# A change to a kernel

A Trainium2 kernel in Tile. Each change is traced through the code before it is run; then its result is given, and at the end why.

## The inputs

From the reference program:

~~~python
D_MODEL = 1024
BATCH = 1
SEQ = 512
DEPTH = 1
GRID_W = 64
CTX_LEN = 256
GLA_HEADS = 4
GLA_DK = 64
GLA_DV = 128
GLA_KEY = GLA_HEADS * GLA_DK
GLA_VAL = GLA_HEADS * GLA_DV
GLA_RANK = 16
GLA_CHUNK = 64
GATE_NORMALIZER = 16.0
POOL_WINDOWS = (2, 4, 8, 16)
POOL_GROUPS = 4
POOL_CH = 128
POOL_WIDTH = POOL_GROUPS * POOL_CH
N_BRANCHES = 2
N_EXPERTS = 16
D_EXPERT = 1024
EC_CAPACITY = 2
EPS = 1e-6
CTX_COLS = (GLA_KEY, GLA_VAL, GLA_RANK, GLA_RANK)
N_CTX_COLS = GLA_KEY + GLA_VAL + 2 * GLA_RANK
ALL_COLS = (N_CTX_COLS, GLA_KEY, GLA_VAL, POOL_WIDTH, N_BRANCHES * D_MODEL)
D_IN = N_CTX_COLS + GLA_KEY + GLA_VAL + POOL_WIDTH + N_BRANCHES * D_MODEL
DEPTH_2 = 2
HEAD_DIM = 64
ROPE_THETA = 10000.0
NORM_EPS = 1e-6
QUERY_BLOCK = 128
N_MEM = 256
SWA_HEADS = 8
SWA_KV_HEADS = 2
SWA_WINDOW = 128
NSA_HEADS = 8
NSA_KV_GROUPS = 2
NSA_CMP_BLOCK = 32
NSA_CMP_STRIDE = 16
NSA_SEL_BLOCK = 64
NSA_N_SEL = 16
NSA_WINDOW = 512
NSA_FORCE_BONUS = 1e4
MLA_HEADS = 8
N_BRANCH = 3
def setup_inputs(seed=0):
    out = dict(first_inputs(seed))
    for name, value in second_inputs(seed + 1).items():
        if name != "x":
            out[name + "_2"] = value
    return out
def setup_inputs(seed=0):
    import zlib
    import numpy as np
    out = dict(_drawn_inputs(seed))
    spreads = {}
    factors = {'ctx': 2.72,
     'c_ctx': 3.761,
     'norm1_g': 6.382,
     'norm2_g': 7.023,
     'b_decay': 6.935,
     'gla_norm_g': 8.0,
     'swa_sinks_2': 5.187,
     'nsa_pe_k_2': 8.0,
     'nsa_pe_v_2': 2.712,
     'mla_q_norm_2': 4.65,
     'mla_kv_norm_2': 2.802,
     'norm_xattn_2': 3.425}
    for name, (base, spread) in spreads.items():
        noise = np.random.default_rng([zlib.crc32(name.encode()), seed]).standard_normal(out[name].shape)
        drawn = base * np.exp(spread * noise) if base else spread * noise
        out[name] = jnp.asarray(drawn.astype(out[name].dtype))
    for name, factor in factors.items():
        out[name] = (out[name] * factor).astype(out[name].dtype)
    return out
~~~

## The kernel

This version passes the check below. Parts that the changes do not touch are left out, as marked.

~~~python
from contextlib import ExitStack
import concourse.bass as bass
import concourse.tile as tile
from concourse import mybir
F32 = mybir.dt.float32
F32R = mybir.dt.float32r
I32 = mybir.dt.int32
U8 = mybir.dt.uint8
AF = mybir.ActivationFunctionType
ALU = mybir.AluOpType
AX = mybir.AxisListType.X
P = 128
T = 512
NT = 4
CT = 256
D = 1024
ND = 8
EPS = 1e-6
NEG = -1e30
class Kern:
    def __init__(self, tc, a, out):
        self.tc, self.nc, self.a, self.out = tc, tc.nc, a, out
    NG, NF, NP = 10, 3, 8
    def bank(self, tag, bufs):
        return self.psum.tile([P, 512], F32, tag=tag, name=tag, bufs=bufs)
    def hi_lo(self, src, hi, lo, scale=None):
        nc = self.nc
        if scale is None:
            nc.scalar.copy(hi, src)
            nc.vector.tensor_tensor(lo, src, hi.bitcast(F32), op=ALU.subtract)
        else:
            nc.scalar.activation(hi, src, AF.Copy, scale=scale)
# ... lines 33 to 42 stand in the diff
    def piece(self, src, q, t=None):
        if t is None:
            t = self.ring.tile([P, 2, D], F32, tag="pc", name="pc", bufs=self.NP)
        self.nc.sync.dma_start(t, src[q * 256:(q + 1) * 256, :].rearrange("(k p) c -> p k c", p=P))
# ... lines 47 to 58 stand in the diff
        hi, lo = self.wtiles(nk, C)
        self.hi_lo(raw, hi, lo)
        return hi, lo
    def mm3(self, ps, w, x, ks, start=True, stop=True):
# ... lines 63 to 68 left out
    def proj_T(self, ps, w, c, M, x, n0, N, nk, start=True, stop=True, k0=0):
        self.mm3(
            ps,
            tuple((lambda k, t=t: t[:, k, c:c + M]) for t in w),
            tuple((lambda k, t=t: t[:, k, n0:n0 + N]) for t in x),
            [(k, k0 + k) for k in range(nk)], start, stop,
        )
    def proj_tok(self, ps, w, c, C, x, n0, nk, start=True, stop=True, k0=0):
        nc = self.nc
        for k in range(nk):
            xh, xl = (t[:, k0 + k, n0:n0 + P] for t in x)
            wh, wl = (t[:, k, c:c + C] for t in w)
            nc.tensor.matmul(ps, xh, wh, start=start and k == 0, stop=False)
            nc.tensor.matmul(ps, xh, wl, start=False, stop=False)
            nc.tensor.matmul(ps, xl, wh, start=False, stop=stop and k == nk - 1)
    def sq_acc(self, acc, src, first, N):
        nc = self.nc
        if first:
            nc.scalar.activation(acc, src, AF.Square)
            return
        sq = self.sp.tile([P, 512], F32, tag="tm", name="sq", bufs=5)
        nc.scalar.activation(sq[:, :N], src, AF.Square)
        nc.vector.tensor_tensor(acc, acc, sq[:, :N], op=ALU.add)
    def rsqrt(self, v, nt):
        nc = self.nc
        y, w = (self.sp.tile([P, 8], F32, tag="rs", name="rs", bufs=6)[:, :nt] for _ in range(2))
        nc.vector.tensor_scalar(y.bitcast(I32), v.bitcast(I32), 1, None, op0=ALU.logical_shift_right)
        nc.vector.tensor_scalar(y.bitcast(I32), y.bitcast(I32), -1.0, 1597463007.0, op0=ALU.mult, op1=ALU.add)
        for _ in range(3):
# ... lines 98 to 103 left out
        ps = self.bank(self.pst, 2)
# ... lines 105 to 111 left out
        ps = self.bank(self.pst, 2)
# ... lines 113 to 115 left out
    def rstd(self, acc, n, N, dst):
        self.spread(self.inv_rms(acc, n, N // P), N, dst)
    def load_rms(self, src, nt, dst, queue):
        nc, sp = self.nc, self.sp
        tms = []
        s = sp.tile([P, 8], F32, tag="rs", name="rs", bufs=6)[:, :nt]
        for t in range(nt):
            tm = self.cp.tile([P, D], F32, tag=f"tm{nt}", name="tm", bufs=nt)
            queue.dma_start(tm, src[t * P:(t + 1) * P, :])
            sq = self.cp.tile([P, D], F32, tag="tm2", name="sq", bufs=2) if nt == 4 else self.cp.tile([P, D], F32, tag="tm4", name="sq", bufs=4)
            nc.scalar.activation(sq, tm, AF.Square, accum_out=s[:, t:t + 1])
            tms.append(tm)
        nc.vector.tensor_scalar(s, s, 1.0 / D, EPS, op0=ALU.mult, op1=ALU.add)
# ... lines 129 to 134 left out
        for k in range(ND):
            ps = self.bank("t", 2)
            for t in range(nt):
                nc.tensor.transpose(ps[:, t * P:(t + 1) * P], tms[t][:, k * P:(k + 1) * P], self.ident)
            (nc.scalar.copy if k % 2 else nc.vector.tensor_copy)(dst[:, k], ps[:, :nt * P])
    def columns(self, name, parts, pool=None, queue=None):
        nc = self.nc
        n = sum(v.shape[0] // P for v in parts)
        rows = self.tmp("rows")[:, :P]
        cols = (pool or self.cst).tile([P, n], F32, name=name)
        r, offs = 0, []
        for v in parts:
            m = v.shape[0] // P
            (queue or nc.gpsimd).dma_start(rows[r:r + m, :], v.rearrange("(k p) -> k p", p=P))
            offs.append(r)
            r += m
        ps = self.bank(*(("pv", 1) if name in ("cols0", "cols1") else (self.pst, 2)))
        nc.tensor.transpose(ps[:, :n], rows[:n, :], self.ident[:n, :n])
        nc.vector.tensor_copy(cols, ps[:, :n])
        return cols, offs
    def run(self):
        tc, nc, a = self.tc, self.nc, self.a
# ... lines 157 to 168 stand in the diff
        src = self.a[name]
        t = (pool or self.cst).tile(list(src.shape), dt, name=name)
        self.nc.gpsimd.dma_start(t, src)
        return t
    def block1(self):
        tc, nc, a = self.tc, self.nc, self.a
        with tc.tile_pool(name="wp", bufs=1, reuse_waits="tile") as self.wp, tc.tile_pool(name="b1", bufs=1, reuse_waits="tile") as self.sp, tc.tile_pool(name="dr1", bufs=1, space=bass.MemoryType.DRAM) as self.dram:
            self.wps = [self.wp]
            with tc.tile_pool(name="psA", bufs=1, space=bass.MemoryType.PSUM, reuse_waits="tile") as self.psum:
                names = ["ada_b", "norm1_g", "norm2_g", "final_norm_g", "pool_scale", "gla_norm_g"]
                flat = [a[n] if len(a[n].shape) == 1 else a[n][0] for n in names]
                self.cv, _ = self.columns("cols0", [a["c"][0], a["c_ctx"]], queue=nc.sync)
                cols, off = self.columns("cols1", flat)
                self.c1 = {n: cols[:, o:o + v.shape[0] // P] for n, o, v in zip(names, off, flat)}
# ... lines 183 to 189 stand in the diff
        th = sp.tile([P, 2, ND], F32, name="cth")
        cv = self.cv.rearrange("p (i k) -> p i k", i=2)
        nc.scalar.activation(th, cv, AF.Tanh, scale=0.5)
# ... lines 193 to 195 left out
        self.hi_lo(cc, ch[:, 0], ch[:, 1])
        self.ch = ch.rearrange("p z i k -> p (z i) k")
        self.ada01 = self.cst.tile([P, 2, 16], F32, name="ada01")
    def ada_first(self, n):
        nc, sp = self.nc, self.sp
        w = self.a["ada_w"][0]
        ps = self.bank("s", 2)
        for q in range(4):
            if q % 2:
                raw = self.wraw(w, q * 256, 2, n * 512, 512)
            else:
                raw = self.cp.tile([P, 2, 512], F32, tag="aw", name="aw", bufs=3)
                nc.sync.dma_start(raw, w[q * 256:q * 256 + 256, n * 512:n * 512 + 512].rearrange("(k p) c -> p k c", p=P))
            w2 = ()
            if q % 2:
                w2 = self.wtiles(2, 512)
                self.hi_lo(raw, *w2)
            for i in range(2):
# ... lines 214 to 216 left out
                if not w2:
                    nc.tensor.matmul(ps[:4, :], self.ch[:, :, k].bitcast(F32), raw[:, i, :], start=k == 0, stop=False)
        row = self.cp.tile([4, 512], F32, tag="adarow", name="adarow", bufs=1)
        nc.scalar.copy(row, ps[:4, :])
        ps = self.bank("s", 2)
        for m in range(4):
            nc.tensor.transpose(ps[:, 4 * m:4 * m + 4], row[:, m * P:(m + 1) * P], self.ident[:4, :4])
        t = sp.tile([P, 4, 2, 2], F32, tag="adat", name="adat", bufs=2)
        nc.vector.tensor_copy(t, ps[:, 0:16].rearrange("p (m z i) -> p m z i", z=2, i=2))
        c = slice(4 * n, 4 * n + 4)
# ... lines 227 to 233 left out
    def ada_part(self, n, sp):
# ... lines 235 to 238 left out
        acc = sp.tile([P, 512], F32, tag="adaacc", name="adaacc", bufs=1)
        for q in range(4):
            raw = sp.tile([P, 2, 512], F32, tag="aw", name="aw", bufs=3)
# ... lines 242 to 248 left out
        ps = self.bank("t", 2)
# ... lines 250 to 266 left out
    def mixer1(self):
        tc, nc, a, sp = self.tc, self.nc, self.a, self.sp
        hx = tuple(sp.tile([P, ND, T], F32R, name=f"hx{i}") for i in range(2))
        og = tuple(sp.tile([P, 4, T], F32R, tag=f"og{i}", name="og", bufs=1) for i in range(2))
        W = a["w_in"][0]
# ... lines 272 to 274 left out
        with tc.tile_pool(name="gla0", bufs=1, reuse_waits="tile") as gp:
# ... lines 276 to 284 left out
            with tc.tile_pool(name="b1c", bufs=1, side="right", reuse_waits="tile") as cp:
# ... lines 286 to 337 left out
        self.cstb = self.late.enter_context(tc.tile_pool(name="cstb", bufs=1, side="right", reuse_waits="tile"))
        with tc.tile_pool(name="pm", bufs=1, side="right", reuse_waits="tile") as mo:
            pm = tuple(mo.tile([P, 4, T], F32R, name=f"pm{i}") for i in range(2))
            with tc.tile_pool(name="mo", bufs=1, side="right", reuse_waits="tile") as mo:
                y0 = mo.tile([P, ND, T], F32, name="ya")
                self.fill = [lambda f=f: self.after(f) for f in gates[self.NG:]] + [lambda c=c: self.merge(0, c, og, hx, y0) for c in range(ND)]
                with tc.tile_pool(name="plp", bufs=1, reuse_waits="tile") as pp:
# ... lines 345 to 362 left out
        self.mrp = right(self.mr, "mr")
# ... lines 364 to 366 left out
        return self.sp.tile([P, T], F32, tag="gate", name="gate", bufs=3)
# ... lines 368 to 373 left out
        ps = self.bank("mm", 3)
        self.proj_T(ps, w, 0, P, hx, 0, T, ND)
        g = self.gate_tile()
        nc.scalar.activation(g, ps, AF.Tanh, scale=0.5)
# ... lines 378 to 383 left out
        ps = self.bank("mm", 3)
# ... lines 385 to 389 left out
        nc.vector.scalar_tensor_tensor(t, g, 1.0, ps, op0=ALU.add, op1=ALU.mult)
        nc.gpsimd.tensor_tensor(t, t, y0[:, c], op=ALU.add)
        self.hi_lo(t, y[0][:, c], y[1][:, c], scale=0.5)
    def mixer1_out(self, y, xs, ep, freq, mem):
        nc, a = self.nc, self.a
        E, mp = 16, self.mrp
        wr, wr2 = (mp.tile([P, ND, E], F32, name=n) for n in ("wrt", "wr2"))
        nc.gpsimd.dma_start(wr, a["w_router"][0].rearrange("(k p) e -> p k e", p=P))
        nc.vector.tensor_tensor(wr2, wr, self.a2.unsqueeze(2).to_broadcast([P, ND, E]), op=ALU.mult)
        ps = self.bank("t", 2)
# ... lines 400 to 405 left out
        psr = self.bank("pv", 1)
        acc = self.sp.tile([P, 512], F32, tag="acc", name="acc", bufs=1)
        def rows(j):
# ... lines 409 to 438 left out
        ps = self.bank("t", 2)
# ... lines 440 to 452 left out
        ps = self.bank("t", 2)
# ... lines 454 to 476 left out
    def gla(self, gp, hx, kd, vt, la, og):
        nc, a, sp = self.nc, self.a, self.sp
        W = a["w_in"][0]
# ... lines 480 to 487 left out
        for h in range(4):
# ... lines 489 to 505 left out
            for o, n in ((0, NT), (T, 2)):
# ... lines 507 to 514 left out
                B, E, M = big("B", 2)[:, :N], big("E", 2)[:, :N], big("M", 2)[:, :N]
# ... lines 516 to 522 left out
                if o == 0:
# ... lines 524 to 527 left out
                    E = big("E", 2)[:, :N]
                    nc.scalar.activation(E, M, AF.Exp)
                    nc.vector.tensor_tensor(q2, qd, E, op=ALU.mult)
                    E = big("E", 2)[:, :N]
                    nc.scalar.activation(E, M, AF.Exp, scale=-1.0)
                    nc.vector.tensor_tensor(k3, kd[h][:, 0:T], E, op=ALU.mult)
                    M = big("M", 2)[:, :N]
# ... lines 535 to 538 left out
                E = big("E", 2)[:, :N]
# ... lines 540 to 580 left out
            for d in range(2):
                ps = self.bank("s", 2)
                r = slice(64 * d, 64 * d + 64)
                for t in range(NT):
                    tt = slice(t * P, (t + 1) * P)
# ... lines 586 to 596 left out
            th, sg = big("th"), big("sg", 4)
# ... lines 598 to 600 left out
            for t in range(NT):
                tt = slice(t * P, (t + 1) * P)
# ... lines 603 to 608 left out
            acc = sp.tile([P, 512], F32, tag="tm", name="oacc", bufs=5)
# ... lines 610 to 615 left out
    def pool_branch(self, pp, pm):
        nc, a = self.nc, self.a
        rows, cols = self.const("k_prow", pool=pp), self.const("k_pcol", pool=pp)
# ... lines 619 to 656 left out
    def moe(self):
        tc, nc, a, sp = self.tc, self.nc, self.a, self.sp
        E, CAP = 16, 64
        cst = self.cst
        xT = self.xT
        hh = self.hh
        oh = sp.tile([P, NT, E * CAP], F32R, name="oh")
        slot = sp.tile([P, NT, E], F32, name="slot")
        iota = self.const("k_iota", pool=sp)
        def one_hot(g, t):
            nc.vector.tensor_tensor(
                oh[:, t, g * 256:(g + 1) * 256].rearrange("p (e s) -> p e s", s=CAP),
                iota.unsqueeze(1).to_broadcast([P, 4, CAP]),
                slot[:, t, 4 * g:4 * g + 4].unsqueeze(2).to_broadcast([P, 4, CAP]), op=ALU.is_equal)
# ... lines 671 to 673 left out
        self.hi_lo(self.aff, affs[:, :, 0:E], affs[:, :, 32:48])
        with tc.tile_pool(name="moe0", bufs=1, reuse_waits="tile") as mp, tc.tile_pool(name="psB", bufs=1, space=bass.MemoryType.PSUM, reuse_waits="tile") as self.psum:
# ... lines 676 to 685 left out
            for t in range(NT):
                nc.tensor.transpose(ps[:, t * E:(t + 1) * E], aT[:, t * P:(t + 1) * P], self.ident[:E, :E])
# ... lines 688 to 692 left out
            nc.tensor.matmul(ps[:, 64:128], self.ones, mf, start=True, stop=True)
            tot = mp.tile([P, NT, E], F32, name="tot")
            nc.vector.tensor_copy(tot, ps[:, 64:128].rearrange("p (t e) -> p t e", e=E))
            nc.vector.tensor_scalar(slot, ps[:, 0:64].rearrange("p (t e) -> p t e", e=E), 1.0, None, op0=ALU.add)
            for t in range(1, NT):
                nc.vector.tensor_tensor(slot[:, t:NT], slot[:, t:NT], tot[:, t - 1:t].to_broadcast([P, NT - t, E]), op=ALU.add)
# ... lines 699 to 706 stand in the diff
            fill = []
            lp = ohT = None
            def pump(n=1):
                for f in fill[:n]:
                    f()
                del fill[:n]
            def gather(g):
                t4 = mp.tile([P, 4, ND, CAP], F32, tag="xg", name="xg", bufs=2)
                gc = slice(g * 256, (g + 1) * 256)
# ... lines 716 to 720 left out
                def factors():
# ... lines 722 to 726 left out
                    nc.scalar.copy(r, p[:, :256])
# ... lines 728 to 739 left out
            def slots():
                def turn(p):
                    ps = self.bank("sc", 1)
                    for t in range(NT):
                        nc.tensor.transpose(ps[:, t * P:(t + 1) * P], oh[:, t, p * P:(p + 1) * P].bitcast(F32), self.ident)
                    (nc.scalar.copy if p % 2 else nc.vector.tensor_copy)(ohT[:, p], ps)
                def weights(i):
                    ps = self.bank("sc", 1)
                    for t in range(NT):
                        nc.tensor.matmul(ps[:48, :], affs[:, t, :], oh[:, t, i * 512:(i + 1) * 512], start=t == 0, stop=t == NT - 1)
                    lo = mp.tile([E, 512], F32, tag="half", name="half", bufs=2)
                    nc.scalar.copy(lo, ps[32:48, :])
                    al = mp.tile([E, 512], F32, tag="gs", name="gs", bufs=2)
                    nc.vector.tensor_tensor(al, ps[0:E, :], lo, op=ALU.add)
                    pt = self.bank("sc", 1)
# ... lines 755 to 761 stand in the diff
                    w = pre[q] if pre else self.piece(src, q)
                    for k in range(2):
                        c = 2 * q + k
                        for side in range(2):
                            h = (c + side) % 2
                            nc.tensor.matmul(pss[h][64 * side:64 * side + 64, :], x[:, c, :], w[:, k, h * 512:(h + 1) * 512],
                                             start=c < 2, stop=c > 5)
                    if q % 2:
                        pump()
                return pss
            def whole(ps, tag):
                b = mp.tile([CAP, 512], F32, tag="half", name="half", bufs=2)
                nc.scalar.copy(b, ps[64:128, :])
                s = mp.tile([CAP, 512], F32, tag=tag, name=tag, bufs=2)
                nc.vector.tensor_tensor(s, ps[0:64, :], b, op=ALU.add)
                return s
            acts, aTs, ys = {}, {}, {}
            def up(e):
                gps = product(a["w_gate_e"][0, e], xg[e], "g", None if e else self.pre)
                gs = [whole(ps, "gs") for ps in gps]
                for g in gs:
                    th = mp.tile([CAP, 512], F32, tag="half", name="th", bufs=2)
                    nc.scalar.activation(th, g, AF.Tanh, scale=0.5)
                    nc.vector.scalar_tensor_tensor(g, th, 1.0, g, op0=ALU.add, op1=ALU.mult)
                ups = product(a["w_up_e"][0, e], xg[e], "u")
                acts[e] = []
                for g, ps in zip(gs, ups):
                    u = whole(ps, "us")
                    nc.vector.tensor_tensor(u, u, g, op=ALU.mult)
                    acts[e].append(u)
            def turn(e):
                psT = self.bank("x", 1)
                for h, g in enumerate(acts.pop(e)):
                    for i in range(4):
                        f = 4 * h + i
                        nc.tensor.transpose(psT[:, f * CAP:(f + 1) * CAP], g[:, i * P:(i + 1) * P], self.ident[:CAP, :CAP])
# ... lines 798 to 811 stand in the diff
                    nc.vector.tensor_tensor(ys[p][1][r, c], y, ys[p][0][r, c].bitcast(F32), op=ALU.subtract)
            def scatter(ps_):
                def chunk(k):
# ... lines 815 to 818 left out
                            nc.tensor.matmul(ps, ys[p][i][:, k * P:(k + 1) * P], ohT[:, p, :], start=n == 0, stop=n == 2 * len(ps_) - 1)
                            n += 1
                    nc.vector.scalar_tensor_tensor(xT[:, k], ps, self.gt2[:, k:k + 1], xT[:, k], op0=ALU.mult, op1=ALU.add)
# ... lines 822 to 830 stand in the diff
                    if e == 0:
                        self.pres.close()
                        lp = self.pres.enter_context(tc.tile_pool(name="late", bufs=1, side="right", reuse_waits="tile"))
                        ohT = lp.tile([P, E // 2, T], F32R, name="ohT")
                        fill += slots()
                    if e % 4 == 0 and e + 4 < E:
                        fill += gather(e // 4 + 1)
                if e:
                    down(e - 1)
                    if e in (4, 8, 12):
                        fill += scatter([e // 2 - 2, e // 2 - 1])
                    elif e in (14, 16):
                        fill += scatter([e // 2 - 1])
                if e < E:
                    turn(e)
            pump(len(fill))
        self.pres.close()
        self.hhs.close()
    def unit(self, name, dt=F32R):
        return self.sp.tile([P, 512], dt, tag="un", name=name, bufs=self.NU)
    def tmp(self, name, dt=F32):
        return self.sp.tile([P, 512], dt, tag="tm", name=name, bufs=5)
    def block2(self):
# ... lines 854 to 856 left out
        with (
            tc.tile_pool(name="wp2", bufs=1, reuse_waits="tile") as self.wp,
            tc.tile_pool(name="cst2", bufs=1, reuse_waits="tile") as self.cst,
# ... lines 860 to 862 left out
        ):
            self.wps = [self.wp]
            tabs = []
            for i in range(4):
                t = self.cst.tile([P, T], F32, name=f"rope{i}")
# ... lines 868 to 873 left out
    def pump(self, n):
        for f in self.fill[:n]:
            f()
            if self.side:
                self.side.pop(0)()
        self.fill = self.fill[n:]
    def share(self, slots):
        self.pump(-(-len(self.fill) // slots))
    def constants2(self):
        nc, a, cst = self.nc, self.a, self.cstb
        names = ["norm_mix_2", "norm_xattn_2", "norm_mem_2", "norm_ffn_2", "mla_q_norm_2", "mla_kv_norm_2"]
        parts = [a[n][l] for l in range(2) for n in names] + [a["norm_final_2"]]
# ... lines 886 to 907 left out
        self.rot32f = cst.tile([32, 32], F32, name="rot32f")
        nc.gpsimd.dma_start(self.rot32f, a["k_rot"][0:32, P:P + 32])
        self.cmask = self.const("k_cmask", pool=cst)
        self.roped = self.dram0.tile([4, P, T], F32, name="roped")
        return self.const("k_freq", pool=cst)
    def rope_tables(self, sp, freq, i):
# ... lines 914 to 921 left out
        nc.scalar.activation(r, r, AF.Copy, scale=freq[:, i:i + 1])
# ... lines 923 to 930 left out
        nc.scalar.activation(r, r, AF.Sin, scale=0.5)
        nc.scalar.activation(r, r, AF.Square)
        nc.scalar.activation(r, r, AF.Copy, scale=-2.0, bias=1.0)
        nc.sync.dma_start(self.roped[2 * i], r)
    def memory_rows(self):
        nc = self.nc
        self.memd = self.dram0.tile([P, 2, 4, 512], F32, name="memd")
        two = lambda k: self.xT[:, k:k + 2].rearrange("p a c -> p (a c)")
        s = self.sp.tile([P, 8], F32, tag="rs", name="rs", bufs=6)[:, :2]
        for t in range(2):
            nc.sync.dma_start(two(4 + 2 * t), self.a["mem_2"][0, t * P:(t + 1) * P, :])
            nc.scalar.activation(two(2), two(4 + 2 * t), AF.Square, accum_out=s[:, t:t + 1])
        nc.vector.tensor_scalar(s, s, 1.0 / D, EPS, op0=ALU.mult, op1=ALU.add)
        r = self.rsqrt(s, 2)
        for t in range(2):
            nc.scalar.activation(two(4 + 2 * t), two(4 + 2 * t), AF.Copy, scale=r[:, t:t + 1])
        return [two(4 + 2 * t) for t in range(2)]
    def memory(self, tms, i):
# ... lines 949 to 962 stand in the diff
    def norm_start(self, g):
        acc = self.sp.tile([P, 512], F32, tag="acc", name="acc", bufs=1)
        return g, acc, ([], [])
    def norm_add(self, n, k, x, square=True):
        g, acc, h = n
        hi, lo = self.unit("nh"), self.unit("nl")
        self.hi_lo(x, hi, lo, scale=g[:, k:k + 1])
        h[0].append(hi)
        h[1].append(lo)
        if square:
            self.sq_acc(acc, x, k == 0, T)
    def rtile(self):
        return self.sp.tile([P, T], F32, tag="rstd", name="rstd", bufs=2)
    def norm_end(self, n):
        r = self.rtile()
        self.rstd(n[1], D, T, r)
        return n[2], r
    def first_norm(self):
        nc, xT = self.nc, self.xT
        gf = self.c1["final_norm_g"]
# ... lines 983 to 1005 stand in the diff
        nc.vector.scalar_tensor_tensor(v[:, 4:8], v[:, 0:4], EPS, v[:, 4:8], op0=ALU.mult, op1=ALU.add)
        y = self.rsqrt(v, 8)
        r1, r = self.rtile(), self.rtile()
        self.spread(y[:, 4:8], T, r)
        self.spread(y[:, 0:4], T, r1)
        xd = self.dram.tile([ND, P, 512], F32, name="xd0")
        def keep(k):
# ... lines 1013 to 1019 stand in the diff
    def mmT(self, ps, w, c, M, x, ks, start=True, stop=True, w0=0):
        nc = self.nc
        n = len(ks)
        for i, k in enumerate(ks):
            wh, wl = (t[:, w0 + i, c:c + M] for t in w)
            nc.tensor.matmul(ps, wh, x[0][k], start=start and i == 0, stop=False)
            nc.tensor.matmul(ps, wh, x[1][k], start=False, stop=False)
            nc.tensor.matmul(ps, wl, x[0][k], start=False, stop=stop and i == n - 1)
    def block128(self, src, c0, x, nk=ND, tag="mm"):
        w = self.wload(src, 0, nk, c0, P)
        ps = self.bank(tag, 2)
        self.mmT(ps, w, 0, P, x, range(nk))
        return ps
    def scaled(self, ps, r, name="sc"):
        t = self.tmp(name)
        self.nc.vector.tensor_tensor(t, ps, r, op=ALU.mult)
        return t
    def rope(self, ps, i, r=None):
        nc = self.nc
        cos, sin, rot = self.rope_t[i]
        if r is not None:
            ps = self.scaled(ps, r)
        hi, lo = self.sp.tile([P, 512], F32R, tag="qn", name="qn", bufs=4), self.sp.tile([P, 512], F32R, tag="qn", name="qn", bufs=4)
        self.hi_lo(ps, hi, lo)
        pr = self.bank("pt", 2)
        nc.tensor.matmul(pr, rot, hi, start=True, stop=False)
        nc.tensor.matmul(pr, rot, lo, start=False, stop=True)
        t1, t2 = self.tmp("t1"), self.tmp("t2")
        (nc.vector if r is None else nc.gpsimd).tensor_tensor(t1, ps, cos, op=ALU.mult)
        nc.vector.tensor_tensor(t2, pr, sin, op=ALU.mult)
        nc.vector.tensor_tensor(t1, t1, t2, op=ALU.add)
        return t1, hi, lo
    def q_stack(self, q, s, scale):
        nc = self.nc
        st = self.unit("qst")
        r, o = slice(64 * s, 64 * s + 64), slice(64 - 64 * s, 128 - 64 * s)
# ... lines 1056 to 1080 left out
        return self.sp.tile([P, n], F32, tag=name, name=name, bufs=4)
    def ptiles(self):
        return [self.sp.tile([P, n], F32, tag=f"p{i}", name="p", bufs=2) for i, n in enumerate((256, 256, 384, 512))]
    def flip(self, blocks):
# ... lines 1085 to 1089 left out
        hi = self.sp.tile([P, 512], F32R, tag="ph", name="ph", bufs=3)
        lo = self.sp.tile([P, 512], F32R, tag="pl", name="pl", bufs=3)
# ... lines 1092 to 1114 left out
    def causal_values(self, p, v, O, start=True, stop=True):
# ... lines 1116 to 1122 left out
        first = start
        for i, (blocks, uses) in enumerate(groups):
            f = self.flip([blk(*b) for b in blocks])
            for n, (c0, c1, j, o) in enumerate(uses):
                for z in range(2):
                    nc.tensor.matmul(O[:, o:o + c1 - c0], v[j], f[z][:, c0:c1], start=first,
                                     stop=stop and i == 2 and n == 1 and z == 1, skip_group_check=True)
                    first = False
# ... lines 1131 to 1174 left out
    def heads(self, each, out, n=1):
        oc, O, prev = [None], {}, None
        def done(h, i, use, p):
# ... lines 1178 to 1185 left out
            if h % 2:
                hi, lo = self.unit("oh"), self.unit("ol")
# ... lines 1188 to 1198 left out
    def layer(self, l, h, r, xd):
        nc, a, xT, g = self.nc, self.a, self.xT, self.g2[l]
        W = a["w_in_2"][l]
        fill = self.fill
# ... lines 1203 to 1219 left out
        def queries(gr):
            ps = self.bank("o", 2)
            for pp in range(2):
# ... lines 1223 to 1227 left out
                for t in range(NT):
                    o = ps[:, t * P + pp * 64:t * P + pp * 64 + 64]
                    tt = slice(t * P, (t + 1) * P)
# ... lines 1231 to 1251 left out
        def latent(i):
            t = self.scaled(self.block128(W, 2072 + i * P, h), r, "lat")
            nc.sync.dma_start(latd[i], t)
            if i in (0, 3):
                m["acc"] = self.sp.tile([P, 512], F32, tag="acc", name="acc", bufs=1)
# ... lines 1257 to 1260 left out
            t = self.sp.tile([P, 512], F32, tag="gt", name="gl", bufs=3)
# ... lines 1262 to 1264 left out
        def lat_norm():
            for key, i0, n, gl, y in (("ql", 0, 3, g["mla_q_norm_2"], m["ys"][0]), ("kl", 3, 2, g["mla_kv_norm_2"], m["ys"][1])):
# ... lines 1267 to 1269 left out
                for i in range(n):
                    t, hi, lo = self.tmp("lat"), self.unit("lh"), self.unit("ll")
# ... lines 1272 to 1294 left out
                        nc.tensor.transpose(pt[:, t * P:(t + 1) * P], m["pc"][gr][:, t * P:(t + 1) * P], self.ident)
# ... lines 1296 to 1327 left out
        t = self.sp.tile([P, 512], F32, tag="gt", name="gt", bufs=3)
        self.nc.vector.tensor_tensor(t, self.block128(W, 2744 + b * D + c * P, h), r, op=ALU.mult)
        self.nc.scalar.activation(t, t, AF.Tanh, scale=0.5)
        return t
    def branch(self, l, b, c, g, o, y=None):
        nc, xT = self.nc, self.xT
        W = self.a[("w_br_a_2", "w_br_b_2", "w_br_c_2")[b]][l]
        ps = self.block128(W, c * P, o, 4)
# ... lines 1336 to 1339 left out
        nc.vector.scalar_tensor_tensor(t, g, 1.0, ps, op0=ALU.add, op1=ALU.mult)
        nc.gpsimd.tensor_tensor(xT[:, c], xT[:, c], t, op=ALU.add)
        if b == 2:
            hi, lo = self.unit("yh"), self.unit("yl")
# ... lines 1344 to 1346 left out
    def misc(self, W, h, r, kpd):
        nc = self.nc
        raw = self.wp.tile([P, 1024], F32, tag="wr", name="wr", bufs=3)[:, :512].rearrange("p (k c) -> p k c", c=64)
# ... lines 1350 to 1352 left out
        w = self.wp.tile([P, 1024], F32R, tag="wh", name="wh", bufs=2).rearrange("p (k c) -> p k c", c=P)
        self.hi_lo(raw, w[:, :, 0:64], w[:, :, 64:128])
        ps = self.bank("mm", 2)
# ... lines 1356 to 1371 left out
        cos, sin, _ = self.rope_t[1]
# ... lines 1373 to 1432 left out
        nc.vector.reduce_max(m, e3, axis=AX)
# ... lines 1434 to 1436 left out
        nc.vector.reduce_sum(d, e3, axis=AX)
# ... lines 1438 to 1443 left out
    def mla_pe(self, l, ql, ped):
        nc, a = self.nc, self.a
        for g in range(2):
# ... lines 1447 to 1453 left out
            pe = [self.sp.tile([P, 512], F32R, tag="qn", name="pe", bufs=4) for _ in range(2)]
            self.hi_lo(q, *pe, scale=96 ** -0.5)
            for z in range(2):
                nc.sync.dma_start(ped[g, z], pe[z].bitcast(F32))
    def mla_pair(self, l, pp, ql, kl, ped, kpd, out):
        nc, a = self.nc, self.a
        tiles = [[self.unit("mq") for _ in range(4)] for _ in range(2)]
# ... lines 1461 to 1467 left out
        self.hi_lo(r4[:, :, :, 0:64], *(t.rearrange("p k (h e) -> p k h e", e=64) for t in w))
        ps = self.bank("mm", 2)
        self.mmT(ps, w, 0, P, ql, range(3))
        for s in range(2):
            self.hi_lo(ps[64 * s:64 * s + 64], tiles[s][0][0:64], tiles[s][1][0:64], scale=96 ** -0.5)
        r4 = self.wraw(a["mla_w_kv_b_2"][l], 0, 2, pp * 256, 256).rearrange("p k (h e) -> p k h e", e=P)
        w = self.wtiles(4, P)
        wk, wv = tuple(t[:, 0:2] for t in w), tuple(t[:, 2:4] for t in w)
        self.hi_lo(r4[:, :, :, 0:64], *(t.rearrange("p k (h e) -> p k h e", e=64) for t in wk))
        self.hi_lo(r4[:, :, :, 64:128], *(t.rearrange("p k (h e) -> p k h e", e=64) for t in wv))
        ps = self.bank("mm", 2)
        self.mmT(ps, wk, 0, P, kl, range(2))
        for s in range(2):
            self.hi_lo(ps[64 * s:64 * s + 64], tiles[s][2][0:64], tiles[s][3][0:64])
        ps = self.bank("mm", 2)
        for t in range(NT):
            tt = slice(t * P, (t + 1) * P)
            for k in range(2):
                nc.tensor.matmul(ps[:, tt], kl[0][k][:, tt], wv[0][:, k, :], start=k == 0, stop=False)
                nc.tensor.matmul(ps[:, tt], kl[0][k][:, tt], wv[1][:, k, :], start=False, stop=False)
                nc.tensor.matmul(ps[:, tt], kl[1][k][:, tt], wv[0][:, k, :], start=False, stop=k == 1)
        p4 = ps.rearrange("p (t h d) -> p t h d", h=2, d=64)
        for s in range(2):
            v = self.unit("mv").rearrange("p (t d) -> p t d", d=P)
# ... lines 1492 to 1502 stand in the diff
                for z in range(2):
                    m = self.unit("mh")
                    nc.sync.dma_start(m.bitcast(F32), self.memd[:, z, i])
                    hm[z].extend(m[:, 256 * s:256 * s + 256] for s in range(2))
        def part(i):
            raw = self.wraw(W, 0, ND, i * P, P)
            w = self.wtiles(ND, P)
            nc.scalar.copy(w[0], raw)
            (nc.gpsimd if pool else nc.vector).tensor_tensor(w[1], raw, w[0].bitcast(F32), op=ALU.subtract)
            ps = self.bank("mm", 2)
            self.mmT(ps[:, :256], w, 0, P, hm, range(ND))
            t = self.sp.tile([P, 512], F32R, tag="gt", name="xkv", bufs=3)
            if i < 4:
                self.hi_lo(ps[:, :256], t[:, 0:256], t[:, 256:512])
            else:
                f = self.tmp("xv")
                nc.scalar.copy(f[:, :256], ps[:, :256])
                pt = self.bank("pt", 2)
                for q in range(2):
# ... lines 1522 to 1528 stand in the diff
        self.pump(3)
        kv = []
        for i in range(8):
            t = self.unit("xkv")
            nc.sync.dma_start(t.bitcast(F32), self.kvd[l][i])
            kv.append(t.rearrange("p (n c) -> p n c", n=2))
        out = ([], [])
        def query(hd, tag="mm"):
            q = self.unit("xq"), self.unit("xql")
            self.hi_lo(self.scaled(self.block128(a["w_xq_2"][l], hd * P, h, tag=tag), r), *q, scale=sc)
            return q
        def probs(hd, q):
# ... lines 1541 to 1543 left out
            for u in range(2):
                s = self.bank("s", 2)
                c = slice(2 * u, 2 * u + 2)
                for i in range(2):
                    t = 2 * u + i
                    o, tt = s[:, i * 256:(i + 1) * 256], slice(t * P, (t + 1) * P)
                    nc.tensor.matmul(o, q[0][:, tt], kt[:, 0], start=True, stop=False)
                    nc.tensor.matmul(o, q[0][:, tt], kt[:, 1], start=False, stop=False)
                    nc.tensor.matmul(o, q[1][:, tt], kt[:, 0], start=False, stop=True)
                nc.vector.tensor_reduce(nm[:, c], s.rearrange("p (t c) -> p t c", t=2), op=ALU.max, axis=AX, negate=True)
# ... lines 1554 to 1560 left out
        def values(hd, p):
            vt = kv[4 + hd]
            O = self.bank("o", 2)
            for j in range(2):
                f = self.flip([p[t][:, j * P:(j + 1) * P] for t in range(NT)])
                c = slice(j * P, (j + 1) * P)
# ... lines 1567 to 1569 left out
            hi, lo = self.unit("xoh"), self.unit("xol")
# ... lines 1571 to 1589 left out
    def ffn(self, l, h, r):
        nc, a, xT = self.nc, self.a, self.xT
        F = 2816
        W, Wd = a["w_gate_up_2"][l], a["w_down_2"][l]
# ... lines 1594 to 1596 left out
        for f0, nf in ((0, 13), (13, 9)):
            act = ([], [])
            for f in range(f0, f0 + nf):
# ... lines 1600 to 1606 left out
                hi, lo = self.unit("ah"), self.unit("al")
# ... lines 1608 to 1628 left out
        nc, sp, x = self.nc, self.sp, self.xT
        if j == 0:
            self.facc = sp.tile([P, 512], F32, tag="acc", name="acc", bufs=1)
# ... lines 1632 to 1653 left out
def constants():
# ... lines 1655 to 1657 left out
    same = (i[:, None] // 64) == (i[None, :] // 64)
    lo = i[:, None] <= i[None, :]
# ... lines 1660 to 1678 left out
    for n, dim in enumerate((64, 32)):
        half = dim // 2
# ... lines 1681 to 1719 left out
~~~

## The check

Each version is built for the chip and then run in the instruction-level simulator with its race detector on. The run must end, and the outputs must be finite and agree with the reference within bounds. A version can fail by a data race, a semaphore race, a deadlock, NaN or inf, wrong values, a read of memory that it has not written, or a refusal by the build. The simulator fills memory that was never written with NaN and refuses most reads of bytes that still belong to an earlier tile. Tile gives a tile its slot at its first write; tiles of one tag take their slots in the order in which the code first writes them, while other ready work may be reordered; a deadlock over slots is found when the kernel is built.

## Change 1, to the kernel above

~~~diff
--- before.py
+++ after.py
@@ -33,10 +33,7 @@
             nc.vector.scalar_tensor_tensor(lo, src, scale, hi.bitcast(F32), op0=ALU.mult, op1=ALU.subtract)
     def wraw(self, src, r0, nk, c0, C):
         self.nraw += 1
-        if self.ring:
-            raw = self.ring.tile([P, 2, D], F32, tag="pc", name="wr", bufs=self.NP)[:, 0]
-        else:
-            raw = self.wps[self.nraw % len(self.wps)].tile([P, 1024], F32, tag="wr", name="wr", bufs=3)
+        raw = self.wps[self.nraw % len(self.wps)].tile([P, 1024], F32, tag="wr", name="wr", bufs=3)
         raw = raw[:, :nk * C].rearrange("p (k c) -> p k c", c=C)
         self.lastw = self.nc.sync.dma_start(raw, src[r0:r0 + nk * P, c0:c0 + C].rearrange("(k p) c -> p k c", p=P)).ins
         return raw
@@ -47,12 +44,8 @@
         return t
     def wtiles(self, nk, C):
         self.nw += 1
-        if self.ring:
-            t = self.ring.tile([P, 2, D], F32R, tag="pc", name="wh", bufs=self.NP)
-            hi, lo = t[:, 0], t[:, 1]
-        else:
-            wp = self.wps[self.nw % len(self.wps)]
-            hi, lo = (wp.tile([P, 1024], F32R, tag=tag, name=tag, bufs=2) for tag in ("wh", "wl"))
+        wp = self.wps[self.nw % len(self.wps)]
+        hi, lo = (wp.tile([P, 1024], F32R, tag=tag, name=tag, bufs=2) for tag in ("wh", "wl"))
         return tuple(t[:, :nk * C].rearrange("p (k c) -> p k c", c=C) for t in (hi, lo))
     def wload(self, src, r0, nk, c0, C):
         raw = self.wraw(src, r0, nk, c0, C)
@@ -157,12 +150,14 @@
         with tc.tile_pool(name="cst", bufs=1, reuse_waits="tile") as self.cst, tc.tile_pool(name="dr0", bufs=1, space=bass.MemoryType.DRAM) as self.dram0, ExitStack() as self.late:
             cst = self.cst
             self.pst = "t"
-            self.nraw, self.nw, self.ring = 0, 0, None
+            self.nraw, self.nw = 0, 0
             self.fill, self.side, self.kvd = [], [], [self.dram0.tile([8, P, 512], F32, name=f"kv{l}") for l in range(2)]
             self.xT = cst.tile([P, ND, T], F32, name="xT")
             self.ident = self.const("k_ident")
             self.ones = cst.tile([P, P], F32, name="ones")
             nc.vector.memset(self.ones, 1.0)
+            self.pick = cst.tile([P, 1], F32, name="pick")
+            nc.vector.reduce_sum(self.pick, self.ident[:, 0:P:32], axis=AX)
             self.block1()
             self.block2()
     def const(self, name, dt=F32, pool=None):
@@ -183,7 +178,6 @@
                 self.mixer1()
         with tc.tile_pool(name="ring", bufs=1, reuse_waits="tile") as self.ring, tc.tile_pool(name="moe", bufs=1, reuse_waits="tile") as self.sp:
             self.moe()
-        self.ring = None
     def ada_start(self):
         nc, sp = self.nc, self.sp
         cc = self.cc = sp.tile([P, 2, ND], F32, name="cc")
@@ -699,8 +693,7 @@
             nc.vector.tensor_tensor(slot, slot, mk, op=ALU.mult)
             for t in range(NT):
                 one_hot(0, t)
-            for f in self.mem_kv(0, range(8), True, tuple([h[:, k] for k in range(ND)] for h in self.hm)):
-                f()
+            self.mem_kv0()
         self.mr.close()
         with tc.tile_pool(name="moe1", bufs=1, reuse_waits="tile") as mp, tc.tile_pool(name="psC", bufs=1, space=bass.MemoryType.PSUM, reuse_waits="tile") as self.psum:
             xg = {}
@@ -755,7 +748,7 @@
                     for e in range(8):
                         nc.tensor.transpose(pt[:CAP, e * E:(e + 1) * E], al[:, e * CAP:(e + 1) * CAP], self.ident[:E, :E])
                     nc.vector.tensor_copy(wgt[:, 8 * i:8 * i + 8], pt[:CAP, 8 * i:8 * i + 7 * (E + 1) + 1:E + 1])
-                return [lambda i=i: weights(i) for i in range(2)] + [lambda p=p: turn(p) for p in range(E // 2)]
+                return [lambda i=i: weights(i) for i in range(2)] + [lambda p=p: (turn(p), turn(p + 1)) for p in range(0, E // 2, 2)]
             def product(src, x, tag, pre=None):
                 pss = [self.bank(tag, 2) for _ in range(2)]
                 for q in range(4):
@@ -798,14 +791,27 @@
                 t = mp.tile([P, ND, CAP], F32, tag="aT", name="aT", bufs=2)
                 nc.scalar.activation(t, psT.rearrange("p (k s) -> p k s", s=CAP), AF.Copy, scale=0.5)
                 aTs[e] = t
+            def half(src, x, h):
+                ps = self.bank("y", 2)
+                for q in range(2):
+                    t = self.ring.tile([P, 2, D], F32, tag="pc", name="pc", bufs=self.NP).rearrange("p a c -> p (a c)")
+                    t = t.rearrange("p (k c) -> p k c", c=512)
+                    nc.sync.dma_start(t, src[q * 512:(q + 1) * 512, h * 512:(h + 1) * 512].rearrange("(k p) c -> p k c", p=P))
+                    for k in range(4):
+                        c = 4 * q + k
+                        s = 64 * (c % 2)
+                        nc.tensor.matmul(ps[s:s + 64, :], x[:, c, :], t[:, k, :], start=c < 2, stop=c > 5)
+                pump()
+                return ps
             def down(e):
-                yps = product(a["w_down_e"][0, e], aTs.pop(e), "y")
+                W, x = a["w_down_e"][0, e], aTs.pop(e)
+                yps = product(W, x, "y") if e < E - 1 else None
                 p, s = divmod(e, 2)
                 if s == 0:
                     ys[p] = tuple(lp.tile([P, D], F32R, tag=f"y{i}", name=f"y{i}", bufs=2) for i in range(2))
                 r = slice(64 * s, 64 * s + 64)
                 for h in range(2):
-                    y = whole(yps[h], "yo")
+                    y = whole(yps[h] if yps else half(W, x, h), "yo")
                     c = slice(h * 512, h * 512 + 512)
                     nc.vector.tensor_scalar(y, y, wgt[:, e:e + 1], None, op0=ALU.mult)
                     nc.scalar.copy(ys[p][0][r, c], y)
@@ -822,9 +828,7 @@
                 return [lambda k=k: chunk(k) for k in range(ND)]
             for f in gather(0):
                 f()
-            for g in range(1, 4):
-                for t in range(NT):
-                    one_hot(g, t)
+            fill += [lambda g=g: [one_hot(g, t) for t in range(NT)] for g in range(1, 4)]
             for e in range(E + 1):
                 if e < E:
                     up(e)
@@ -949,14 +953,14 @@
         nc = self.nc
         g, g1 = (self.g2[l]["norm_mem_2"] for l in range(2))
         if i == 0:
-            self.hm = tuple(self.mrp.tile([P, ND, 256], F32R, name=f"hm{i}") for i in range(2))
+            self.hm = self.mrp.tile([P, ND, 256], F32, name="hm")
         ps = self.bank("t", 2)
         m = [self.tmp("m", F32R) for _ in range(2)]
         for s in range(2):
             k, c = 2 * i + s, slice(256 * s, 256 * s + 256)
             for t in range(2):
                 nc.tensor.transpose(ps[:, s * 256 + t * P:s * 256 + (t + 1) * P], tms[t][:, k * P:(k + 1) * P], self.ident)
-            self.hi_lo(ps[:, c], *(h[:, k] for h in self.hm), scale=g[:, k:k + 1])
+            nc.vector.tensor_scalar(self.hm[:, k], ps[:, c], g[:, k:k + 1], None, op0=ALU.mult)
             self.hi_lo(ps[:, c], *(h[:, c] for h in m), scale=g1[:, k:k + 1])
         for z in range(2):
             nc.sync.dma_start(self.memd[:, z, i], m[z].bitcast(F32))
@@ -983,23 +987,24 @@
         n = self.norm_start(self.g12)
         for k in range(ND):
             self.norm_add(n, k, xT[:, k], False)
-        acc = n[1]
-        psr = self.bank("o", 2)
+        psr = [self.bank("o", 2) for _ in range(2)]
         for k in range(ND):
-            sq = self.unit("sq", F32)
-            nc.gpsimd.tensor_tensor(sq, xT[:, k], xT[:, k], op=ALU.mult)
-            nc.tensor.matmul(psr[0:1, :], self.ones[:, 0:1], sq, start=k == 0, stop=k == ND - 1)
-            sg = self.unit("sg", F32) if k else acc
+            q = slice(32 * (k % 4), 32 * (k % 4) + 32)
+            sq, sg = (self.unit(s, F32) for s in ("sq", "sg"))
+            if k % 2:
+                nc.scalar.activation(sq, xT[:, k], AF.Square)
+            else:
+                nc.gpsimd.tensor_tensor(sq, xT[:, k], xT[:, k], op=ALU.mult)
             nc.scalar.activation(sg, xT[:, k], AF.Square, scale=gf[:, k:k + 1])
-            if k:
-                nc.vector.tensor_tensor(acc, acc, sg, op=ALU.add)
-        row = self.tmp("row")
-        nc.scalar.copy(row[0:1, :], psr[0:1, :])
+            for ps, s in zip(psr, (sq, sg)):
+                nc.tensor.matmul(ps[q, :], self.ones[:, 0:32], s, start=k < 4, stop=k > 3)
+        rows = [self.tmp("row") for _ in range(2)]
+        nc.scalar.copy(rows[0], psr[0])
+        nc.vector.tensor_copy(rows[1], psr[1])
         ps = self.bank("pt", 2)
-        for t in range(NT):
-            tt = slice(t * P, (t + 1) * P)
-            nc.tensor.matmul(ps[:, 4 + t:5 + t], acc[:, tt], self.ones[:, 0:1], start=True, stop=True)
-            nc.tensor.matmul(ps[:, t:t + 1], row[0:1, tt], self.ones[0:1, 0:1], start=True, stop=True)
+        for i in range(2):
+            for t in range(NT):
+                nc.tensor.matmul(ps[:, 4 * i + t:4 * i + t + 1], rows[i][:, t * P:(t + 1) * P], self.pick, start=True, stop=True)
         v = self.sp.tile([P, 8], F32, name="v8")
         nc.vector.tensor_scalar(v, ps[:, :8], 1.0 / D, None, op0=ALU.mult)
         nc.vector.tensor_scalar(v[:, 0:4], v[:, 0:4], EPS, None, op0=ALU.add)
@@ -1013,7 +1018,7 @@
             t = self.tmp("xb")
             nc.vector.scalar_tensor_tensor(t, xT[:, k], gf[:, k:k + 1], r1, op0=ALU.mult, op1=ALU.mult)
             nc.sync.dma_start(xd[k], t)
-        self.fill += self.mem_kv(1, range(4))
+        self.fill += self.mem_kv(1, range(4), True)
         self.pump(4)
         self.side = [lambda k=k: keep(k) for k in range(ND)]
         return n[2], r, xd
@@ -1492,11 +1497,30 @@
             self.hi_lo(p4[:, :, s], v[:, :, 0:64], v[:, :, 64:128])
             t = tiles[s]
             out[2 * pp + s] = (t[0], t[1]), (t[2], t[3]), [v[:, i] for i in range(NT)]
-    def mem_kv(self, l, parts, pool=False, hm=None):
+    def mem_kv0(self):
+        nc, W = self.nc, self.a["w_xkv_2"][0]
+        for i in range(0, 8, 2):
+            w = self.ring.tile([P, 2, D], F32, tag="pc", name="pc", bufs=self.NP).rearrange("p a c -> p (a c)")
+            w = w.rearrange("p (k c) -> p k c", c=256)
+            nc.sync.dma_start(w, W[:, i * P:i * P + 256].rearrange("(k p) c -> p k c", p=P))
+            ps = self.bank("mm", 2)
+            for s in range(2):
+                c = slice(s * P, s * P + P)
+                for k in range(ND):
+                    lhs, rhs = (w[:, k, c], self.hm[:, k]) if i < 4 else (self.hm[:, k, c], w[:, k])
+                    nc.tensor.matmul(ps[:, s * 256:s * 256 + 256], lhs, rhs, start=k == 0, stop=k == ND - 1)
+            for s in range(2):
+                t = self.sp.tile([P, 512], F32R, tag="gt", name="xkv", bufs=4)
+                src, dst = ps[:, s * 256:s * 256 + 256], [t[:, z * 256:z * 256 + 256] for z in range(2)]
+                if i >= 4:
+                    src = ps.rearrange("p (q h d) -> p q h d", q=2, d=P)[:, :, s]
+                    dst = [z.rearrange("p (q d) -> p q d", d=P) for z in dst]
+                self.hi_lo(src, *dst)
+                nc.gpsimd.dma_start(self.kvd[0][i + s], t.bitcast(F32))
+    def mem_kv(self, l, parts, pool=False):
         nc, a = self.nc, self.a
         W = a["w_xkv_2"][l]
-        first = hm is None
-        hm = hm or ([], [])
+        hm = ([], [])
         d = self.kvd[l]
         def start():
             for i in range(4):
@@ -1522,7 +1546,7 @@
                     nc.tensor.transpose(pt[:, q * P:(q + 1) * P], f[:, q * P:(q + 1) * P], self.ident)
                 self.hi_lo(pt[:, :256], t[:, 0:256], t[:, 256:512])
             nc.sync.dma_start(d[i], t.bitcast(F32))
-        return [start] * first + [lambda i=i: part(i) for i in parts]
+        return [start] + [lambda i=i: part(i) for i in parts]
     def cross(self, l, h, r):
         nc, a, xT = self.nc, self.a, self.xT
         sc = 128 ** -0.5
~~~

### Trace

1. The diff, in order.
- `wraw`, `wtiles`: the branches that used `self.ring` go; raw and hi/lo tiles always come from `self.wps`.
- `run`, `block1`: `self.ring` is not initialised or reset to None; new `self.pick` [P,1] in `cst`.
- `moe`: `mem_kv0()` replaces `mem_kv(0, ..., hm)`; `turn` closures are paired; a new `half` serves the last expert in `down`; `one_hot` for groups 1 to 3 moves into `fill`.
- `memory`: `self.hm` becomes one F32 tile [P,8,256].
- `first_norm`: two "o" banks, quadrant outputs, `pick`.
- `mem_kv`: loses `hm`; the second-layer call gains `pool=True`.

2. Can a `wraw` or `wtiles` call during `moe` now reach a closed `wp`? The printed `moe` callers were `mem_kv` parts only. `mem_kv0` takes `self.ring.tile` directly, and `half` and `piece` do too. In block2 `self.wps = [self.wp]` is set before use. No printed line reads `self.ring` before the `with` binds it. Left-out lines could call otherwise; nothing printed does.

3. `pick`: `self.ident[:, 0:P:32]` takes columns 0, 32, 64 and 96. The sum along the free axis is 1 at partitions 0, 32, 64, 96 and 0 elsewhere. `ident` was filled by the DMA in `const` on the preceding lines, and Tile orders it. The tile lives in the pool opened in `run`; block2 rebinds `self.cst`, but that outer pool stays open and `self.pick` keeps its tile.

4. Who writes `hm` before `mem_kv0`? `memory(i)` writes k = 2i and 2i+1 by `nc.vector.tensor_scalar(self.hm[:, k], ps[:, c], g[:, k:k + 1], ...)`, covering 0 to 7 for i = 0..3. It has one PSUM input, a [P,1] scalar and SBUF output: legal on VectorE. `self.mr.close()` follows `mem_kv0`, so `mrp` is open for the reads.

5. `mem_kv0`, i = 0: `w` is 2048 words seen as [P,8,256], columns 0..255, rows k*128+p. For s = 0, lhsT `w[:, k, 0:128]` and rhs `hm[:, k]` give a [128,256] output in columns 0..255; s = 1 fills 256..511. That is K transposed for heads 0 and 1, stored to `kvd[0][0]` and `[1]` as hi in 0:256 and lo in 256:512, the layout of the old `part`.
The s = 1 start clears bits of the whole bank, but the s = 0 group has already ended, and data stays.

6. i = 4 and 6: lhsT is `hm[:, k, c]` (token block s), rhs `w[:, k]` of 256 columns. So the bank holds (q token block, h head, d). `[:, :, s]` selects head s as [P,2,128], and dst is q*128+d inside each half. The old code transposed `f[:, q*P:(q+1)*P]` into the same q blocks. i = 6 writes `kvd[0][6]` and `[7]`. The question of swapped block and head ends in agreement. Operands are plain F32 on both sides of the matmul.

7. Ring deadlock? "pc" has 8 slots. `mem_kv0` needs tiles that are free after their own matmuls, so 8 slots serve. The "gt" tile with 4 bufs adds 2 KiB against a removed `tmp("xv")` use and an 8 KiB smaller `hm`; the total cannot be formed.

8. Are the deferred one-hots early enough? `gather(0)` uses group 0, done in `moe0`. `fill` starts with three closures. `up(0)` calls `product` twice, with `pump()` at q = 1 and 3: 4 pumps for 3 items. All of `oh` is therefore written before `slots()` and `gather(1)` join the queue. `slot` and `iota` are in `sp`, outlasting `moe0`.

9. Is `wgt` written before `down(0)` reads it? The queue after `up(0)` is weights 0, weights 1, four turn pairs, gather(1). `up(1)` pumps 4 items: both weights and two pairs. `down(0)` then pumps 2 more inside its product before `wgt[:, 0:1]` is read. For `xg[4]`, the pumps before `up(4)` number 18 (three `up` and three `down`), with 6 plus the gather items queued, against 10 plus the same items before. Pairing relaxes this. The paired `turn` uses one "sc" bank twice, in program order, each copied out before the next.

10. `half` for e = 15: q = 0 covers c = 0..3 and q = 1 covers 4..7, with row block c*128, matching `x[:, c]`. Even c go to partitions 0:64, odd to 64:128. Start at c < 2 and stop at c > 5 give each half one start and one stop; the halves lie in different quadrants, whose bits the Trainium skill (PSUM) treats as independent. Width h*512 agrees with `whole`. "y" has two banks; `whole` reads the first, and the second allocation takes the other. All 16 closing items are drained by `pump(len(fill))`.

11. `first_norm`: k = 0..3 start quadrants 0..3 of each "o" bank, k = 4..7 accumulate and stop. Do four open groups in one bank collide? Start clears only the written quadrant, 32 outputs being exactly one. Column position 96 is among the 0/32/64/96 that the Trainium skill (TensorE) lists. Inputs span 128 rows, so no different row tiles meet in a bank. All 128 partitions are written before the full copies into `rows`.

12. The final sums: `rows[i]` [128 x 128] as lhsT with `pick` adds partitions 0, 32, 64, 96, that is all eight chunks. i = 0 gives columns 0..3 (plain squares), i = 1 columns 4..7 (scaled), the same places as before for `v`. The `psr` loop pairs sq with bank 0 and sg with bank 1 correctly.

13. `acc` from `norm_start` is now never written. Does anything read it? `first_norm` returns `n[2], r, xd`, and `norm_add` was called with `square` False. A tile takes a slot only at first write, so it holds none.
Units: 16 `nh`/`nl` are held, and sq/sg are 16 short-lived tiles instead of 15; each frees after its matmul. Two held at once per trip is what the old loop needed too.

14. `mem_kv(1, range(4), True)` puts `w[1]` on GpSimd: both inputs and output are SBUF. `start` is always first in the list, so `hm` is filled before `part(0)`.

15. Forecast: the riskiest new accesses are the quadrant-3 output in `first_norm`, permitted by the listed tile positions, and the deferred `one_hot`, closed by FIFO `fill` and four pumps in `up(0)`. A space refusal or builder objection remains possible on unseen totals, but no printed line leads to a fault. The version is expected to pass.

Verdict before the run: it passes the check (chance of passing: 80 in 100).

### Result

The version passed the check. It also gave the right result on a Trainium2 chip.

## Why change 1 passed

A near version deadlocked:

~~~text
DeadlockException: Deadlock detected!
Tile gs_4559 (needed by I-4560, InstTensorTensor from kernel.py::746) is waiting for a slot of tag 'gs' (without tag= or offset=, a tile's tag is its name) of pool 'moe1' (bufs=2); all of that tag's slots are held by gs_4526, gs_4530.
Tile pc_4842 (needed by I-4843, InstDMACopy from kernel.py::43) is waiting for a slot of tag 'pc' (without tag= or offset=, a tile's tag is its name) of pool 'ring' (bufs=8); all of that tag's slots are held by pc_4731, pc_4737, pc_4749, pc_4755, pc_4779, pc_4785, pc_4797, pc_4803.
[cut]
~~~

From that version to this one:

~~~diff
--- before.py
+++ after.py
@@ -749,5 +749,5 @@
                         nc.tensor.transpose(pt[:CAP, e * E:(e + 1) * E], al[:, e * CAP:(e + 1) * CAP], self.ident[:E, :E])
                     nc.vector.tensor_copy(wgt[:, 8 * i:8 * i + 8], pt[:CAP, 8 * i:8 * i + 7 * (E + 1) + 1:E + 1])
-                return [lambda i=i: weights(i) for i in range(2)] + [lambda p=p: turn(p) for p in range(E // 2)]
+                return [lambda i=i: weights(i) for i in range(2)] + [lambda p=p: (turn(p), turn(p + 1)) for p in range(0, E // 2, 2)]
             def product(src, x, tag, pre=None):
                 pss = [self.bank(tag, 2) for _ in range(2)]
@@ -829,5 +829,5 @@
             for f in gather(0):
                 f()
-            fill += [lambda g=g, t=t: (one_hot(g, t), one_hot(g, t + 1)) for g in range(1, 4) for t in (0, 2)]
+            fill += [lambda g=g: [one_hot(g, t) for t in range(NT)] for g in range(1, 4)]
             for e in range(E + 1):
                 if e < E:
~~~

The easiest break is tag "gs" of pool "moe1", with two slots. `up(e)` fills both with `gs = [whole(ps, "gs") for ps in gps]` and reads them last in `nc.vector.tensor_tensor(u, u, g, op=ALU.mult)`, after the "u" product. `weights` takes a "gs" tile too, for `al`, so in this code both `weights` must not be pumped inside that "u" product.

What keeps them out is `fill += [lambda g=g: [one_hot(g, t) for t in range(NT)] for g in range(1, 4)]`: three items, while `up(0)` pumps four times. The queue is empty when `slots()` is appended, so both `weights` run in the two pumps of `up(1)`'s gate product, before its `gs` tiles are written.

The near version queued six one-hot items. `up(0)` took four; the remaining two used up `up(1)`'s gate pumps, and both `weights` fell into the "u" product. The message fits: a "gs" tile needed by an InstTensorTensor (line 746, which by the hunk's line numbers is the `al` add) waits while gs_4526 and gs_4530 (`up(1)`'s pair, the two "gs" tiles that the code writes just before it) hold both slots. By the code, their release needs `whole(ps, "us")`, whose "half" tile comes in written order after the `lo` tiles of both `weights`: the `lo` of `weights(0)` is held until the waiting add reads it, and that of `weights(1)` waits for the one "sc" bank that the same add has yet to read. The "pc" wait likely follows from the stalled products. The deciding rule, tiles of one tag taking slots in written order, is stated under The check; the message shows only the full slots.

The trace in hindsight. The forecast was right. Steps 8 and 9 carry the deciding counts: three items against four pumps in `up(0)`, then both `weights` among the first pumps of `up(1)`. They were used only for whether `oh` and `wgt` are written in time; the slots of tag "gs" were never tested, and step 7 asked about deadlock only for "pc". Step 15 named the right line for the wrong hazard. Step 10 is false in "All 16 closing items": the last scatter, `[e // 2 - 1]` at e = 16, adds ND = 8, and the 8 pumps of `up(15)`, `down(14)` and `down(15)` match the 8 chunks added at e = 14, so 8 remain if no older backlog stands. The `gather` item count is left out. The pass settles the open space and builder doubts of steps 7 and 15.

To carry over. When work is moved into or regrouped in a queue pumped at fixed points, recount which pump each later closure lands on, and check that its tiles do not share a tag whose slots are all held across that pump by tiles whose release needs work that waits behind that closure.
